# A change to a kernel

A Trainium2 kernel in raw Bass. Each change is traced through the code before it is run; then its result is given, and at the end why.

## The inputs

From the reference program:

~~~python
D_MODEL = 1024
BATCH = 1
SEQ = 256
DEPTH = 2
N_MIXERS = 4
F32 = jnp.float32
ROPE_THETA = 10000.0
DEEPNORM_ALPHA = (2.0 * DEPTH) ** 0.25
DEEPNORM_BETA = (8.0 * DEPTH) ** -0.25
LN_EPS = 1e-5
NEG_INF = -1e30
D_FF = ((8 * D_MODEL + 3 * 256 - 1) // (3 * 256)) * 256
RWKV_HEAD_DIM = 64
RWKV_HEADS = D_MODEL // RWKV_HEAD_DIM
RWKV_LORA_DECAY = 64
RWKV_LORA_ICLR = 64
RWKV_LORA_GATE = 128
RWKV_GN_EPS = 64e-5
GDN_HEAD_DIM = 128
GDN_HEADS = D_MODEL // GDN_HEAD_DIM
GDN_CONV = 4
GDN_CHUNK = 64
GDN_QKV = 3 * GDN_HEADS * GDN_HEAD_DIM
GDN_PROJ = 4 * GDN_HEADS * GDN_HEAD_DIM + 2 * GDN_HEADS
DIFF_HEADS = 8
DIFF_HEAD_DIM = D_MODEL // (2 * DIFF_HEADS)
ATTN_Q_BLOCK = 128
SWA_HEAD_DIM = 64
SWA_Q_HEADS = D_MODEL // SWA_HEAD_DIM
SWA_KV_HEADS = SWA_Q_HEADS // 8
SWA_WINDOW = 128
SWA_QKV = (SWA_Q_HEADS + 2 * SWA_KV_HEADS) * SWA_HEAD_DIM
N_META = 16
BLOCK = 128
SSD_HEADS = 8
SSD_HEAD_DIM = 64
SSD_D = SSD_HEADS * SSD_HEAD_DIM
SSD_GROUPS = 2
SSD_STATE = 64
def setup_inputs(seed=0):
    out = dict(first_inputs(seed))
    for name, value in second_inputs(seed + 1).items():
        if name != "x":
            out[name + "_2"] = value
    return out
def setup_inputs(seed=0):
    import zlib
    import numpy as np
    out = dict(_drawn_inputs(seed))
    spreads = {}
    factors = {'rwkv_w1': 8.0,
     'rwkv_w2': 8.0,
     'rwkv_a0': 5.752,
     'rwkv_k_k': 4.178,
     'rwkv_gn_g': 8.0,
     'rwkv_gn_b': 8.0,
     'gdn_norm_g': 8.0,
     'conv_b_2': 6.205,
     'd_skip_2': 8.0,
     'ssd_norm_g_2': 7.804,
     'fox_f_b_2': 27.984,
     'mla_q_norm_g_2': 8.0,
     'mla_kv_norm_g_2': 8.0}
    for name, (base, spread) in spreads.items():
        noise = np.random.default_rng([zlib.crc32(name.encode()), seed]).standard_normal(out[name].shape)
        drawn = base * np.exp(spread * noise) if base else spread * noise
        out[name] = jnp.asarray(drawn.astype(out[name].dtype))
    for name, factor in factors.items():
        out[name] = (out[name] * factor).astype(out[name].dtype)
    return out
~~~

## The kernel

This version passes the check below. Parts that the changes do not touch are left out, as marked.

~~~python
from contextlib import ExitStack
import numpy as np
import concourse.bass as bass
from concourse import mybir
ALU = mybir.AluOpType
ACT = mybir.ActivationFunctionType
F32 = mybir.dt.float32
F32R = mybir.dt.float32r
AX_X = mybir.AxisListType.X
P = 128
D = 1024
DT = D // P
SEQ = 256
# ... lines 14 to 26 left out
BANKS = 8
# ... lines 28 to 126 left out
def constants():
# ... lines 128 to 150 left out
    add("hsel8", np.concatenate([np.repeat(np.arange(8)[None, :] == j, P, 0) for j in range(8)], 1))
# ... lines 152 to 158 left out
    add("sel12", np.concatenate([np.repeat(np.arange(12)[:, None] == h, P, 1) for h in range(12)], 1))
# ... lines 160 to 178 left out
class Counts:
    def __init__(self):
        self.sent, self.taken, self.last = {}, {}, None
    def sig(self, sem):
        self.sent[sem] = self.sent.get(sem, 0) + 1
        self.last = (sem, self.sent[sem])
        return sem
    def nth(self, sem, n=1):
        self.taken[sem] = self.taken.get(sem, 0) + n
        return self.taken[sem]
def first_and_second_block(nc, stream, ada, params, consts, xin, cin, meta, out):
# ... lines 190 to 194 left out
    nv, na, ng = nc.vector, nc.scalar, nc.gpsimd
    with ExitStack() as ctx:
        def sb(name, shape):
            return ctx.enter_context(nc.sbuf_tensor(name, shape, F32))
# ... lines 199 to 216 left out
        par = sb("par", [P, PC["_n"]])
        con = sb("con", [P, CC["_n"]])
        cond = sb("cond", [P, DT])
        one = sb("one", [P, 1])
        acc = sb("acc", [P, 2, D])
        mods = sb("mods", [P, DEPTH, 48])
# ... lines 223 to 228 stand in the diff
        TOK = sb("TOK", [P, 2, 3, P])
        AZ = sb("AZ", [P, 2, 2, P])
        PP = sb("PP", [P, 4, P])
        cols = sb("cols", [P, 64])
        TC = sb("TC", [P, 3, 24])[:, :, :]
        prob_even = sb("prob_even", [P, 3, TALL])[:, :, :]
        masks = prob_even.rearrange("p a t -> p (a t)")[:, 0:CC["_all"] - CC["_n"]]
        WL = sb("WL", [P, DT, 4])[:, :, :]
        bank = [ctx.enter_context(nc.psum_tensor(f"bank{b}", [P, 512], F32)) for b in range(BANKS)]
# ... lines 238 to 249 left out
        vstep, astep, pool_step = sem("vector_step"), sem("scalar_step"), sem("pool_step")
        full = {r: [sem(f"bank{b}_full_for_{r}") for b in range(BANKS)] for r in ("vector", "scalar")}
        full_for_vector, full_for_scalar = full["vector"], full["scalar"]
        free = {r: [sem(f"bank{b}_free_by_{r}") for b in range(BANKS)] for r in ("vector", "scalar")}
# ... lines 254 to 264 left out
        v2p, a2p = sem("vector_result_for_tensor"), sem("scalar_result_for_tensor")
        v2a, a2v = sem("vector_result_for_scalar"), sem("scalar_result_for_vector")
# ... lines 267 to 291 left out
        def tl(i, j, T=SEQ, t0=0):
            return arena[:, i, j, t0:t0 + T]
        def pc(name, j=0, rows=P, width=1):
            return par[0:rows, PC[name] + j:PC[name] + j + width]
        def cm(name, w=P, off=0, rows=P, r0=0):
            return con[r0:rows, CC[name] + off:CC[name] + off + w]
        ident = cm("ident")
# ... lines 299 to 335 left out
        GRAM_BANKS = ((2, 3), (6, 7))
# ... lines 337 to 398 left out
        def _(eng):
            pe = Counts()
            prev = [None] * BANKS
            at, owed, given_back = [0], [], [0]
            def freed(b):
                r = prev[b] or "vector"
                n = pe.nth(free[r][b], 1 if prev[b] else 0)
                prev[b] = None
                return free[r][b], n
            def mm(o, l, r, start=True, stop_=True, hold=False):
                ins = nc.tensor.matmul(o, l, r, start=start, stop=stop_, skip_group_check=True)
                if owed and not hold:
                    ins.then_inc(owed.pop(0), 1)
                return ins
            def transpose_to(o, x, rows=P, hold=False):
                ins = nc.tensor.transpose(o, x, con[0:rows, CC["ident"]:CC["ident"] + rows])
# ... lines 415 to 417 left out
            def closing(b, reader):
                prev[b] = reader
                return full[reader][b]
            def told(b, reader):
                return full[reader][b]
# ... lines 423 to 527 left out
            def norm(T):
# ... lines 529 to 533 left out
                mm(bank[4][:, 0:T], cm("mean"), tl(XAS, 7, T, t0), False, True, hold=True).then_inc(told(4, "vector"), 1)
                eng.wait_ge(squared, pe.nth(squared, 8))
                mm(bank[5][:, 0:T], cm("mean"), tl(9, 7, T), False, True, hold=True).then_inc(told(5, "vector"), 1)
# ... lines 537 to 576 left out
            def row_sums(src_slot, b, reader, sel, width, wait=None):
                eng.wait_ge(*freed(b))
                for j in range(DT):
                    m = mm(bank[b][0:width, 0:SEQ], cm(sel, width, width * j), tl(src_slot, j), j == 0,
                           j == 7, hold=j == 7)
                    if j == 7:
                        m.then_inc(told(b, reader), 1)
            def spread(rows, sel, nrows, banks, close=closing):
                for j in range(DT):
                    b = banks[j // 2]
                    if j % 2 == 0:
                        eng.wait_ge(*freed(b))
                    m = mm(bank[b][:, 256 * (j % 2):256 * (j % 2) + SEQ], cm(sel, P, P * j, nrows), rows,
# ... lines 590 to 595 stand in the diff
                for f in range(DT):
                    m = mm(bank[b][:, f:f + 1], acc[:, n % 2, P * f:P * f + P], one[:, :], True, True, hold=f == 7)
                    if f == 7:
                        m.then_inc(piece_summed, 1)
                prev[b] = "vector"
            def stream_slab(a):
# ... lines 602 to 614 left out
            def sum_rows(n):
# ... lines 616 to 622 left out
                prev[6], prev[7] = None, "vector"
# ... lines 624 to 627 left out
            B4 = [0, 1, 2, 3]
            project("rwkv_k", 0, 8, 8, L[0], SEQ, B4, "scalar", ready=lerp_ready)
# ... lines 630 to 632 left out
            for k in range(8):
# ... lines 634 to 636 left out
                if k == 7:
                    m.then_inc(told(4, "scalar"), 1)
            owed.append(lerp_used)
            eng.wait_ge(lerp_ready, pe.nth(lerp_ready, 8))
            for k in range(8):
                wk = ring[:, ((at[0] - 8 + k) // BLOCKS) % RING, (at[0] - 8 + k) % BLOCKS, :]
                m = mm(bank[5][64:128, 0:SEQ], wk[:, 64:128], L[0](k), k == 0, k == 7, hold=k == 7)
                if k == 7:
                    m.then_inc(told(5, "scalar"), 1)
            owed.append(lerp_used)
            eng.wait_ge(a2p, pe.nth(a2p, 2))
            for n in range(8):
# ... lines 649 to 651 left out
                mm(bank[b][:, 0:SEQ], wk[0:64, :], small[0:64, 0, 0:SEQ], True, True, hold=True).then_inc(closing(b, "scalar"), 1)
                eng.wait_ge(*freed(b + 1))
                mm(bank[b + 1][:, 0:SEQ], wk[64:128, :], small[64:128, 0, 0:SEQ], True, True, hold=True).then_inc(closing(b + 1, "scalar"), 1)
            project("rwkv_r", 0, 8, 8, L[1], SEQ, B4, "scalar", ready=lerp_ready)
            owed.append(lerp_used)
            sum_piece(FIRST, 6, later_piece)
            project("rwkv_v", 0, 8, 8, L[0], SEQ, B4, "scalar", ready=lerp_ready)
# ... lines 659 to 661 left out
            project("g2", 0, 8, 1, lambda k: small[:, 1, 0:SEQ], SEQ, B4, "scalar", final=True)
# ... lines 663 to 665 left out
            row_sums(9, 4, "vector", "hsel", 16)
            eng.wait_ge(v2p, pe.nth(v2p))
            row_sums(3, 5, "scalar", "hsel", 16)
            eng.wait_ge(v2p, pe.nth(v2p))
# ... lines 670 to 688 left out
            def grams(g, j):
                banks = GRAM_BANKS[g]
# ... lines 691 to 828 left out
            prev[4] = None
            for c in (1, 2):
# ... lines 831 to 833 left out
                for j in range(DT):
                    for e in range(2):
# ... lines 836 to 839 left out
                        if last:
                            m.then_inc(closing(c, "vector"), 1)
# ... lines 842 to 844 left out
            for j in range(DT):
                b = B4[j % 4]
                eng.wait_ge(*freed(b))
                if j >= 4:
                    eng.wait_ge(v2p, pe.nth(v2p))
                for c in (1, 2, 3):
                    for e in range(2):
# ... lines 852 to 855 left out
                        if last:
                            m.then_inc(told(b, "vector"), 1)
            sum_rows(len(PIECES) - 2)
            eng.wait_ge(v2p, pe.nth(v2p, 4))
            row_sums(5, 4, "scalar", "hsel", 16)
# ... lines 861 to 863 left out
            spread(small[:, 0, 0:SEQ], "hselT", P, B4, told)
            eng.wait_ge(a2p, pe.nth(a2p))
            row_sums(3, 5, "vector", "hsel", 16)
# ... lines 867 to 869 left out
            eng.wait_ge(v2p, pe.nth(v2p))
            spread(small[:, 2, 0:SEQ], "hselT", P, B4)
            spread(small[:, 1, 0:SEQ], "hselT", P, B4)
            eng.wait_ge(v2p, pe.nth(v2p))
# ... lines 874 to 878 left out
            first_four("gdn", [("gdn_in", 0, n) for n in range(4)], SEQ, [told(b, "vector") for b in B4])
            prev[0:4] = ["scalar"] * 4
# ... lines 881 to 883 left out
            for k in range(8):
                c = slice(16 * k, 16 * k + 8)
                by_parts(bank[4][0:8, 0:SEQ], w_high[:, c], w_low[:, c], input_high("gdn", k, SEQ),
                         input_rest(k, SEQ), k == 0, k == 7, told(4, "scalar"))
            for k in range(8):
                c = slice(16 * k + 8, 16 * k + 16)
                by_parts(bank[5][0:8, 0:SEQ], w_high[:, c], w_low[:, c], input_high("gdn", k, SEQ),
                         input_rest(k, SEQ), k == 0, k == 7, told(5, "scalar"))
            project_by_parts("gdn", "gdn_in", 0, 20, SEQ, B4, "vector", n0=4, freed_by="scalar")
# ... lines 893 to 903 stand in the diff
                                 hold=n == 5)
                if n == 5:
                    m.then_inc(told(4, "vector"), 1)
            eng.wait_ge(v2p, pe.nth(v2p))
            gc, beta = arena[:, 9, 4, 0:SEQ], arena[:, 9, 0, 0:SEQ]
            def chunk_rows(row, cc):
# ... lines 910 to 912 left out
            def token_forms(p, hb):
                b = (4, 6, 7, 5)[hb]
                eng.wait_ge(*freed(b))
                for n, (s, c) in enumerate(((4, 0), (4, 1), (5, 0), (5, 1))):
                    m = transpose_to(bank[b][:, P * n:P * n + P], tl(s, 4 * p + hb)[:, P * c:P * c + P], hold=n == 3)
                    if n == 3:
                        m.then_inc(closing(b, "scalar"), 1)
            for p in range(2):
                for b in range(BANKS):
                    eng.wait_ge(*freed(b))
                mm(of_units(4), ident, mask64("later64").unsqueeze(1).to_broadcast([P, 8, 64]), True, False)
                for hb in range(4):
                    for cc in range(2):
                        last = hb == 3 and cc
                        m = mm(bank[4][half_rows(cc), P * hb:P * hb + P].rearrange("p (c f) -> p c f", c=2),
                               cm("sel12", 64, P * (4 * p + hb)), chunk_rows(gc, cc), False, True, hold=last)
                        if last:
                            m.then_inc(told(4, "scalar"), 1)
                for g in range(2):
                    for u in range(4):
                        h, tau = 4 * p + 2 * g + u // 2, u % 2
                        for cc in range(2):
# ... lines 935 to 938 left out
                            if last:
                                m.then_inc(told(2 + g, "vector"), 1)
                for hb in range(4):
                    for cc in range(2):
                        last = hb == 3 and cc
                        m = mm(bank[5][half_rows(cc), P * hb:P * hb + P].rearrange("p (c f) -> p c f", c=2),
                               cm("sel12", 64, P * (4 * p + hb)), chunk_rows(beta, cc), True, True, hold=last)
                        if last:
                            m.then_inc(closing(5, "vector"), 1)
                for hb in range(4):
                    b = 6 + hb // 2
                    m = mm(bank[b][:, SEQ * (hb % 2):SEQ * (hb % 2) + SEQ], cm("sel12", P, P * (4 * p + hb)), gc, True, True,
                           hold=hb % 2)
                    if hb % 2:
                        m.then_inc(told(b, "scalar"), 1)
# ... lines 954 to 969 left out
                for g in range(2):
                    b = 4 + g
                    for u in range(4):
                        for cc in range(2):
# ... lines 974 to 976 left out
                            if last:
                                m.then_inc(told(b, "vector"), 1)
                for g in range(2):
                    for u in range(4):
                        for cc in range(2):
# ... lines 982 to 984 left out
                            if last:
                                m.then_inc(told(6 + cc, "scalar"), 1)
                for c in range(4):
                    tau, cc = c // 2, c % 2
                    rows, ts = half_rows(cc), slice(64 * c, 64 * c + 64)
                    if c:
# ... lines 991 to 993 left out
                        for hb in range(4):
                            m = mm(bank[0][rows, P * hb:P * hb + P], DKEY[:, cc, hb, tau], DSTATE[:, hb], True, True,
                                   hold=hb == 3)
                            if hb == 3:
                                m.then_inc(told(0, "vector"), 1)
# ... lines 999 to 1005 left out
                    if c < 3:
                        for hb in range(4):
                            m = mm(bank[2][:, P * hb:P * hb + P], DTOK[rows, 2, hb, tau], DNEW[rows, hb, tau], True, True,
                                   hold=hb == 3)
                            if hb == 3:
                                m.then_inc(told(2, "vector"), 1)
                    for hb in range(4):
                        m = mm(bank[1][:, 64 * hb:64 * hb + 64], DNEW[rows, hb, tau],
                               GRAM[rows, hb // 2, hb % 2, tau, 0, 64:P], c == 0, True, hold=hb == 3)
# ... lines 1015 to 1024 stand in the diff
            norm(SEQ)
            T = TALL
            UA = lambda k: tl(US, k, T)
            QT = ((0, 128), (128, 128), (256, 16))
            def by_packed(o, lhs, rhs, hold):
                for i, (s0, sn) in enumerate(QT):
                    m = mm(o[:, s0:T], lhs(i, sn), rhs[0:sn, PK[i]:PK[i] + T - s0], i == 0, i == 2, hold=hold and i == 2)
                return m
            def mixer(l):
                first_four("mixer", [("mix_in", l, n) for n in range(4)], T, [told(b, "vector") for b in B4])
                prev[0:4] = ["scalar"] * 4
                eng.wait_ge(*freed(4))
                w_high, w_low = split_block(("dtf", l, 0, 0))
                for k in range(8):
                    c = slice(12 * k, 12 * k + 12)
                    by_parts(bank[4][0:12, 0:T], w_high[:, c], w_low[:, c], input_high("mixer", k, T),
                             input_rest(k, T), k == 0, k == 7, told(4, "scalar"))
                project_by_parts("mixer", "mix_in", l, 2, T, B4, "vector", n0=4, freed_by="scalar")
                project_by_parts("mixer", "mix_in", l, 13, T, B4, "scalar", n0=6)
# ... lines 1044 to 1047 left out
                for k in range(2):
                    m = mm(bank[4][:, 0:T], cm("ones"), tl(6, k, T), k == 0, k == 1, hold=k)
                    if k:
                        m.then_inc(told(4, "vector"), 1)
                mm(bank[5][:, 0:T], cm("ones"), tl(6, 2, T), True, True, hold=True).then_inc(told(5, "vector"), 1)
                project_by_parts("mixer", "kr", l, 1, T, [7], "vector", n0=1)
                left(-(-at[0] // BLOCKS))
                eng.wait_ge(v2p, pe.nth(v2p))
# ... lines 1056 to 1058 left out
                eng.wait_ge(v2p, pe.nth(v2p))
                eng.wait_ge(*freed(6))
                for i, (s0, sn) in enumerate(QT):
                    for n, row in enumerate((4, 5)):
# ... lines 1063 to 1065 left out
                        if i == 2 and n:
                            m.then_inc(told(6, "vector"), 1)
                eng.wait_ge(a2p, pe.nth(a2p))
                eng.wait_ge(v2p, pe.nth(v2p))
                for i, (s0, sn) in enumerate(QT):
                    b = (2, 3, 6)[i]
                    eng.wait_ge(*freed(b))
                    for j in range(4):
                        m = transpose_to(bank[b][0:sn, P * j:P * j + P], tl(2, j, T)[:, s0:s0 + sn], hold=j == 3)
                        if j == 3:
                            m.then_inc(closing(b, "vector"), 1)
                for i, (s0, sn) in enumerate(QT):
                    b = (7, 0, 1)[i]
                    eng.wait_ge(*freed(b))
                    for n, (s, j) in enumerate(((4, 2), (4, 3), (5, 2), (5, 3))):
                        m = transpose_to(bank[b][0:sn, P * n:P * n + P], tl(s, j, T)[:, s0:s0 + sn], hold=n == 3)
                        if n == 3:
                            m.then_inc(closing(b, "scalar"), 1)
                for g in range(2):
                    for i, (s0, sn) in enumerate(QT):
# ... lines 1086 to 1090 left out
                        if i != 1:
                            m.then_inc(closing(b, "vector"), 1)
# ... lines 1093 to 1196 left out
        def _(eng):
# ... lines 1198 to 1280 left out
            B4 = [0, 1, 2, 3]
# ... lines 1282 to 1315 left out
            act(slot(5)[:, :, 0:SEQ], slot(5)[:, :, 0:SEQ], ACT.Exp, scale=-DECAY_SCALE).then_inc(a.sig(a2v), 1)
            act(slot(9)[:, :, 0:SEQ], slot(9)[:, :, 0:SEQ], ACT.Exp, scale=DECAY_SCALE).then_inc(a.sig(a2v), 1)
            piece_rows(FIRST + PROJECTION_PIECES)
            for i in range(DT // 2):
                for g in range(2):
                    for tau in range(2):
                        b = 4 + tau
                        eng.wait_ge(full_for_scalar[b], a.nth(full_for_scalar[b]))
                        act(TOKENS[g][:, tau], bank[b][:, 0:384].rearrange("p (n f) -> p n f", n=3), ACT.Copy).then_inc(a.sig(astep), 1)
                        act(SIDES[g][:, tau, :, 0:64], bank[b][:, 384:512].rearrange("p (n f) -> p n f", n=2), ACT.Copy).then_inc(a.sig(free["scalar"][b]), 1)
# ... lines 1326 to 1339 left out
                for g in range(2):
                    for cc in (1, 0):
# ... lines 1342 to 1344 left out
                        act(halves(5), bank[b][:, 0:256].rearrange("p (c q f) -> p c q f", c=2, q=2)[:, :, 1], ACT.Copy).then_inc(a.sig(astep), 1)
                        if cc:
                            act(tl(2, j)[:, 64:P], bank[b][:, 256:320], ACT.Copy).then_inc(a.sig(free["scalar"][b]), 1)
                        else:
                            act(halves(2), bank[b][:, 256:512].rearrange("p (c h f) -> p c h f", c=2, h=2)[:, :, 0], ACT.Copy).then_inc(a.sig(a2v if j == DT - 1 else free["scalar"][b]), 1)
# ... lines 1350 to 1352 left out
            eng.wait_ge(v2a, a.nth(v2a, 4))
            act(slot(3)[:, :, 0:SEQ], slot(5)[:, :, 0:SEQ], ACT.Square).then_inc(a.sig(a2p), 1)
            eng.wait_ge(v2a, a.nth(v2a))
            act(small[0:16, 2, 0:SEQ], small[0:16, 2, 0:SEQ], ACT.Sqrt).then_inc(a.sig(a2v), 1)
# ... lines 1357 to 1363 left out
            eng.wait_ge(v2a, a.nth(v2a))
            def soft(r, T, alog):
                act(rows8(2, T, r), rows8(1, T, r), ACT.Abs).then_inc(a.sig(astep), 1)
                eng.wait_ge(*a.last)
                act(cols[0:r, 48:49], pc(alog, rows=r), ACT.Exp).then_inc(a.sig(astep), 1)
                act(rows8(2, T, r), rows8(2, T, r), ACT.Exp, scale=-1.0).then_inc(a.sig(a2v), 1)
            for n in range(24):
                b = n % 4
                if n == 3:
                    eng.wait_ge(full_for_scalar[4], a.nth(full_for_scalar[4]))
                    act(rows8(0), bank[4][0:8, 0:SEQ], ACT.Sigmoid).then_inc(a.sig(astep), 1)
                    eng.wait_ge(full_for_scalar[5], a.nth(full_for_scalar[5]))
                    act(rows8(1), bank[5][0:8, 0:SEQ], ACT.Identity, bias=pc("gdn_dtb", rows=8)).then_inc(a.sig(astep), 1)
                    eng.wait_ge(*a.last)
                    soft(8, SEQ, "gdn_alog")
                eng.wait_ge(v2a, a.nth(v2a))
                act(tl((2, 4, 5)[n // 8], n % 8), XX[:, b].rearrange("p a f -> p (a f)"), ACT.Silu).then_inc(a.sig(free["scalar"][b]), 1)
# ... lines 1381 to 1383 left out
            act(slot(8)[:, :, 0:SEQ], slot(2)[:, :, 0:SEQ], ACT.Square).then_inc(a.sig(astep), 1)
            act(slot(3)[:, :, 0:SEQ], slot(4)[:, :, 0:SEQ], ACT.Square).then_inc(a.sig(a2p), 1)
            for n in range(24, 32):
                b = n % 4
                eng.wait_ge(full_for_scalar[b], a.nth(full_for_scalar[b]))
                act(tl(6, n - 24), bank[b][:, 0:SEQ], ACT.Silu).then_inc(a.sig(free["scalar"][b]), 1)
# ... lines 1390 to 1397 stand in the diff
                    bias=rows8(4)[:, 64 * c + 63:64 * c + 64]).then_inc(a.sig(a2p if c == 3 else astep), 1)
            eng.wait_ge(ebeta_ready, 1)
            act(ebeta, cols[:, 16:32], ACT.Exp, scale=-1.0).then_inc(a.sig(a2v), 1)
            for p in range(2):
                eng.wait_ge(full_for_scalar[4], a.nth(full_for_scalar[4]))
                for u in range(8):
                    hb, tau = u // 2, u % 2
                    col = 16 + 8 * tau + 4 * p + hb
                    act(DECAY[:, hb // 2, u % 4], bank[4][:, 64 * u:64 * u + 64], ACT.Exp, bias=cols[:, col:col + 1]).then_inc(a.sig(decay_ready if u == 7 else astep), 1)
                for q in range(2):
                    eng.wait_ge(full_for_scalar[6 + q], a.nth(full_for_scalar[6 + q]))
                    act(GROW[:, 2 * q:2 * q + 2], bank[6 + q][:, :].rearrange("p (n f) -> p n f", n=2), ACT.Exp).then_inc(a.sig(grow_ready if q else astep), 1)
# ... lines 1410 to 1413 left out
                for hb in range(4):
                    b, h = (4, 6, 7, 5)[hb], 4 * p + hb
                    eng.wait_ge(full_for_scalar[b], a.nth(full_for_scalar[b]))
                    for tau in range(2):
                        by = lambda at: at[:, 8 * tau + h:8 * tau + h + 1]
                        act(DTOK[:, 1, hb, tau], bank[b][:, P * tau:P * tau + P], ACT.Copy, scale=by(ebeta)).then_inc(a.sig(astep), 1)
                        act(DTOK[:, 2, hb, tau], bank[b][:, P * tau:P * tau + P], ACT.Copy, scale=by(cols[:, 32:48])).then_inc(a.sig(astep), 1)
                    for tau in range(2):
                        act(DTOK[:, 0, hb, tau], bank[b][:, 256 + P * tau:256 + P * tau + P], ACT.Copy,
                            scale=cols[:, 8 * tau + h:8 * tau + h + 1]).then_inc(a.sig(free["scalar"][b] if tau else astep), 1)
                for cc in (0, 1):
                    eng.wait_ge(full_for_scalar[6 + cc], a.nth(full_for_scalar[6 + cc]))
                    act(DKEY[:, cc], bank[6 + cc][:, :].rearrange("p (h c f) -> p h c f", h=4, c=2), ACT.Copy).then_inc(a.sig(key_ready), 1)
                for c in range(4):
                    eng.wait_ge(full_for_scalar[1], a.nth(full_for_scalar[1]))
                    act(arena[:, 7, 4 * p:4 * p + 4, 64 * c:64 * c + 64], bank[1][:, 0:256].rearrange("p (h f) -> p h f", h=4), ACT.Copy).then_inc(a.sig(free["scalar"][1]), 1)
# ... lines 1430 to 1436 stand in the diff
            act(input_parts["ffn"][:, :, 0:META], arena[:, US, :, 0:META], ACT.Copy).then_inc(a.sig(a2g), 1)
            norm(SEQ, next_highs(3)), norm_out(3, SEQ)
            T = TALL
            QT = ((0, 128), (128, 128), (256, 16))
            def mixer(l):
                weights_high(STAGE_AT[4 + 3 * l] + 2)
                eng.wait_ge(v2a, a.nth(v2a))
                for n in range(6):
                    b = n % 4
                    if n == 3:
                        eng.wait_ge(full_for_scalar[4], a.nth(full_for_scalar[4]))
                        act(rows8(1, T, 12), bank[4][0:12, 0:T], ACT.Identity, bias=cols[0:12, 50:51], scale=cm("sign12", 1, 0, 12)).then_inc(a.sig(astep), 1)
                        eng.wait_ge(*a.last)
                        soft(12, T, f"alog{l}")
                    eng.wait_ge(v2a, a.nth(v2a))
                    act(tl(2, n, T), tl(3, 4 + b, T), ACT.Silu, bias=pc(f"conv_b{l}", n)).then_inc(a.sig(free["scalar"][b]), 1)
                    if n % 2 == 0:
                        weights_high(STAGE_AT[4 + 3 * l] + HIGHS + n // 2)
                for n in range(13):
# ... lines 1456 to 1458 left out
                    if n < 4:
                        act(tl(3, n, T), src, ACT.Silu).then_inc(a.sig(free["scalar"][b]), 1)
                    elif n < 6:
                        for e in range(2):
                            act(tl(7, 2 * (n - 4) + e, T), src, ACT.Copy, scale=cm("half_fox", 1, e)).then_inc(a.sig(free["scalar"][b] if e else astep), 1)
                    elif n < 10:
                        act(tl(4, n - 6, T), src, ACT.Copy).then_inc(a.sig(free["scalar"][b]), 1)
                    else:
                        act(tl(4, n - 6, T), src, ACT.Copy).then_inc(a.sig(free["scalar"][b]), 1)
# ... lines 1468 to 1471 left out
                eng.wait_ge(v2a, a.nth(v2a))
                act(small[:, 0:2, 0:T], small[:, 0:2, 0:T], ACT.Sqrt).then_inc(a.sig(a2v), 1)
                for n in range(2):
                    eng.wait_ge(full_for_scalar[n], a.nth(full_for_scalar[n]))
                    for e in range(2):
                        act(tl(7, 4 + 2 * n + e, T), bank[n][:, 0:T], ACT.Copy, scale=cm("half_mla", 1, e)).then_inc(a.sig(free["scalar"][n] if e else astep), 1)
                for n in range(4):
                    b = (0, 1, 4, 5)[n]
                    eng.wait_ge(full_for_scalar[b], a.nth(full_for_scalar[b]))
                    act(tl(5, n, T), bank[b][:, 0:T], ACT.Copy).then_inc(a.sig(free["scalar"][b] if n < 3 else a2p), 1)
                for i, (s0, sn) in enumerate(QT):
                    b = (7, 0, 1)[i]
                    eng.wait_ge(full_for_scalar[b], a.nth(full_for_scalar[b]))
                    act(FV[0:sn, i], bank[b][0:sn, 0:256], ACT.Copy).then_inc(a.sig(astep), 1)
                    act(MV[0:sn, i], bank[b][0:sn, 256:512], ACT.Copy).then_inc(a.sig(free["scalar"][b]), 1)
# ... lines 1487 to 1489 left out
                def exps(h):
                    for i, (q0, qn) in enumerate(QT):
                        x = prob(h)[0:qn, i, 0:q0 + qn]
                        eng.wait_ge(logits_masked, a.nth(logits_masked))
                        act(x, x, ACT.Exp, scale=-1.0, bias=least(h, i, qn), accum_out=total(h, i, qn)).then_inc(a.sig(a2v), 1)
# ... lines 1495 to 1498 left out
                def attended(p):
                    b = 6 + p % 2
                    eng.wait_ge(full_for_scalar[b], a.nth(full_for_scalar[b]))
                    act(tl(US, 4 + p, T), bank[b][:, 0:T], ACT.Copy).then_inc(a.sig(free["scalar"][b]), 1)
# ... lines 1503 to 1541 left out
        def _(eng):
# ... lines 1543 to 1732 left out
            S = lambda i: slot(i)[:, :, 0:SEQ]
# ... lines 1734 to 1749 left out
            def two(s, q, T=SEQ):
                return arena[:, s, 2 * q:2 * q + 2, 0:T]
            def pair(b, w_=512):
                return bank[b][:, 0:w_].rearrange("p (n f) -> p n f", n=2)
# ... lines 1754 to 1846 left out
            nv.tensor_scalar(small[0:16, 2, 0:SEQ], bank[5][0:16, 0:SEQ], 1.0 / 64, 64e-5, ALU.mult, ALU.add).then_inc(v.sig(v2a), 1)
            eng.wait_ge(a2v, v.nth(a2v))
            nv.reciprocal(small[0:16, 2, 0:SEQ], small[0:16, 2, 0:SEQ]).then_inc(v.sig(v2p), 1)
            modulation(len(PIECES) - 1, 7)
            for q in range(4):
                eng.wait_ge(full_for_vector[q], v.nth(full_for_vector[q]))
                nv.tensor_tensor(two(5, q), two(5, q), pair(q), ALU.mult).then_inc(v.sig(free["vector"][q]), 1)
            eng.wait_ge(*v.last)
            for j in range(DT):
                nv.tensor_scalar(tl(5, j), tl(5, j), pc("gn_g", j), pc("gn_b", j), ALU.mult, ALU.add).then_inc(v.sig(vstep), 1)
            for q in range(4):
                eng.wait_ge(full_for_vector[q], v.nth(full_for_vector[q]))
                nv.tensor_tensor(two(3, q), two(8, q), pair(q), ALU.mult).then_inc(v.sig(free["vector"][q]), 1)
            eng.wait_ge(*v.last)
            nv.tensor_tensor(S(5), S(5), S(3), ALU.add).then_inc(v.sig(vstep), 1)
            eng.wait_ge(*v.last)
            nv.tensor_tensor(S(5), S(5), arena[:, US, :, META:TALL], ALU.mult).then_inc(v.sig(v2p), 1)
# ... lines 1864 to 1875 left out
            norm(1, SEQ, v2a)
            def softplus(r, T):
                R = lambda n: arena[0:r, 9, n, 0:T]
                eng.wait_ge(a2v, v.nth(a2v))
                nv.tensor_scalar(R(3), R(2), 2.0, None, ALU.add).then_inc(v.sig(vstep), 1)
                eng.wait_ge(*v.last)
                nv.reciprocal(R(3), R(3)).then_inc(v.sig(vstep), 1)
# ... lines 1883 to 1896 left out
            def convolve(n, b, dst, T, weights, stride):
                eng.wait_ge(full_for_vector[b], v.nth(full_for_vector[b]))
                tap = lambda t: pc(weights, stride * t + n)
                nv.tensor_scalar(dst, bank[b][:, 0:T], tap(3), None, ALU.mult).then_inc(v.sig(vstep), 1)
                for s in (1, 2, 3):
                    eng.wait_ge(*v.last)
                    nv.scalar_tensor_tensor(out=dst[:, s:T], in0=bank[b][:, 0:T - s], scalar=tap(3 - s),
                                                 in1=dst[:, s:T], op0=ALU.mult, op1=ALU.add).then_inc(v.sig(v2a if s == 3 else vstep), 1)
# ... lines 1905 to 1913 left out
            eng.wait_ge(*v.last)
            nv.memset(arena[:, 9, 0], 0.0).then_inc(v.sig(vstep), 1)
            nv.memset(arena[:, 9, 4], 0.0).then_inc(v.sig(vstep), 1)
            nv.memset(small[:, 1:3], 0.0).then_inc(v.sig(vstep), 1)
            eng.wait_ge(*v.last)
            for n in range(24):
# ... lines 1920 to 1934 stand in the diff
                    nv.tensor_tensor(two(s, q), two(s, q), pair(q), ALU.mult).then_inc(v.sig(free["vector"][q]), 1)
            eng.wait_ge(full_for_vector[4], v.nth(full_for_vector[4]))
            nv.tensor_copy(cols[:, 0:16], bank[4][:, 0:16]).then_inc(v.sig(vstep), 1)
            nv.tensor_scalar(cols[:, 16:32], bank[4][:, 16:32], -1.0, None, ALU.mult).then_inc(v.sig(ebeta_ready), 1)
            nv.tensor_copy(cols[:, 32:48], bank[4][:, 32:48]).then_inc(v.sig(v2p), 1)
            eng.wait_ge(a2v, v.nth(a2v))
            nv.tensor_tensor(ebeta, ebeta, cols[:, 0:16], ALU.mult).then_inc(v.sig(ebeta_ready), 1)
            for p in range(2):
                eng.wait_ge(decay_ready, v.nth(decay_ready))
                for g in range(2):
# ... lines 1945 to 1953 left out
                    nv.scalar_tensor_tensor(out=mine[:, :, 0:64], in0=LRAW[:, g], scalar=-1.0,
                                            in1=bank[5][:, 256 * g:256 * g + 256].rearrange("p (u f) -> p u f", u=4),
                                            op0=ALU.mult, op1=ALU.mult).then_inc(v.sig(free["vector"][5] if g else vstep), 1)
# ... lines 1957 to 1974 left out
                for c in range(4):
# ... lines 1976 to 1982 left out
                    eng.wait_ge(full_for_vector[2], v.nth(full_for_vector[2]))
                    if c == 0:
                        nv.tensor_copy(DSTATE, bank[2][:, :].rearrange("p (h f) -> p h f", h=4)).then_inc(v.sig(delta_state), 1)
                        continue
                    for hb in range(4):
                        nv.scalar_tensor_tensor(out=DSTATE[:, hb], in0=DSTATE[:, hb], scalar=GROW[:, hb, 64 * c + 63:64 * c + 64],
# ... lines 1989 to 2002 stand in the diff
            residual(SEQ, lambda j: mod1[:, 1, 40 + j:41 + j])
            norm(3, SEQ)
            T = TALL
            QT = ((0, 128), (128, 128), (256, 16))
            def mixer(l):
                eng.wait_ge(*v.last)
                nv.memset(arena[:, 9, 5:7, :], 0.0).then_inc(v.sig(vstep), 1)
                eng.wait_ge(*v.last)
                nv.tensor_tensor(cols[0:12, 50:51], pc(f"dtb{l}", rows=12), cm("sign12", 1, 0, 12), ALU.mult).then_inc(v.sig(v2a), 1)
                R = lambda n: arena[0:12, 9, n, 0:T]
                for n in range(6):
                    convolve(n, n % 4, tl(3, 4 + n % 4, T), T, f"conv_w{l}", 6)
                    if n == 5:
# ... lines 2016 to 2019 left out
                        nv.tensor_tensor_scan(R(5), cm("ones", 1, 0, 12).to_broadcast([12, T]), R(6), 0.0,
# ... lines 2021 to 2024 left out
                nv.tensor_tensor(tl(4, 7, T), bank[6][:, 0:T], cm("cos", T), ALU.mult).then_inc(v.sig(free["vector"][6]), 1)
# ... lines 2026 to 2029 left out
                nv.tensor_scalar(small[:, 1, 0:T], bank[5][:, 0:T], 1.0 / 128, EPS_LN, ALU.mult, ALU.add).then_inc(v.sig(v2a), 1)
                eng.wait_ge(a2v, v.nth(a2v))
                nv.reciprocal(small[:, 0:2, 0:T], small[:, 0:2, 0:T]).then_inc(v.sig(vstep), 1)
                eng.wait_ge(*v.last)
                for k in range(3):
                    nv.scalar_tensor_tensor(out=tl(4, 4 + k, T), in0=tl(4, 4 + k, T),
                                                 scalar=pc(f"mlaq{l}", k) if k < 2 else pc(f"mlakv{l}"),
                                                 in1=small[:, k // 2, 0:T], op0=ALU.mult, op1=ALU.mult).then_inc(v.sig(v2p if k == 2 else vstep), 1)
                eng.wait_ge(full_for_vector[7], v.nth(full_for_vector[7]))
                nv.tensor_tensor(tl(8, 6, T), bank[7][:, 0:T], cm("sin", T), ALU.mult).then_inc(v.sig(free["vector"][7]), 1)
                eng.wait_ge(*v.last)
                eng.wait_ge(*cosines)
                nv.tensor_tensor(tl(4, 7, T), tl(4, 7, T), tl(8, 6, T), ALU.add).then_inc(v.sig(v2p), 1)
                eng.wait_ge(*v.last)
                eng.wait_ge(full_for_vector[2], v.nth(full_for_vector[2]))
                nv.tensor_tensor(tl(8, 6, T), bank[2][:, 0:T], cm("cos", T), ALU.mult).then_inc(v.sig(free["vector"][2]), 1)
                eng.wait_ge(full_for_vector[3], v.nth(full_for_vector[3]))
                nv.tensor_tensor(tl(8, 7, T), bank[3][:, 0:T], cm("sin", T), ALU.mult).then_inc(v.sig(free["vector"][3]), 1)
# ... lines 2048 to 2055 left out
                for i, (s0, sn) in enumerate(QT):
                    nv.tensor_copy(TC[0:sn, i, 0:12], bank[6][0:sn, 24 * i:24 * i + 12]).then_inc(v.sig(vstep), 1)
                    nv.tensor_scalar(TC[0:sn, i, 12:24], bank[6][0:sn, 24 * i + 12:24 * i + 24], -1.0, None, ALU.mult).then_inc(v.sig(v2p if i == 2 else vstep), 1)
                eng.wait_ge(*v.last)
                for i, (s0, sn) in enumerate(QT):
                    b = (2, 3, 6)[i]
                    eng.wait_ge(full_for_vector[b], v.nth(full_for_vector[b]))
                    nv.tensor_tensor(XD[0:sn, i].rearrange("p (h f) -> p h f", h=8),
                                          bank[b][0:sn, :].rearrange("p (h f) -> p h f", h=8),
                                          TC[0:sn, i, 0:8].unsqueeze(2).to_broadcast([sn, 8, 64]), ALU.mult).then_inc(v.sig(free["vector"][b]), 1)
                for g in range(2):
                    for i, (s0, sn) in enumerate(QT):
# ... lines 2068 to 2070 left out
                        nv.tensor_tensor(CB[0:sn, g, PK[i]:PK[i] + T - s0], bank[b][0:sn, o:o + T - s0],
                                         cm("until_packed", T - s0, PK[i], sn), ALU.mult).then_inc(v.sig(free["vector"][b] if i != 1 else vstep), 1)
# ... lines 2073 to 2312 left out
~~~

## The check

Each version is built for the chip and then run in the instruction-level simulator with its race detector on. The run must end, and the outputs must be finite and agree with the reference within bounds. A version can fail by a data race, a semaphore race, a deadlock, NaN or inf, wrong values, a read of memory that it has not written, or a refusal by the build. The simulator fills memory that was never written with NaN and refuses most reads of bytes that still belong to an earlier tile. The race detector takes semaphore waits and drains, with what follows from them, as order. Queue order serves between TensorE's matmuls and transposes, except in the row-tile case below; on another engine it does not order a compute instruction's write after an earlier compute instruction's read, whatever the distance. It also counts as data races, when nothing orders them, two engines on one PSUM bank and 32-partition quadrant, reads included; two matmuls from different row tiles of one tiling mode into one bank and quadrant; and two Pool instructions in which different Q7 cores both read or both write the same 16 partitions, the cores being counted from each operand's start partition. A wait on an engine's compute instruction covers its earlier compute instructions. Most reads of SBUF or PSUM bytes last written under another tensor's name are refused, padding included.

## Change 1, to the kernel above

~~~diff
--- before.py
+++ after.py
@@ -223,6 +223,7 @@
         mod1 = sb("mod1", [P, DEPTH, 48])
         lnc = sb("lnc", [P, 10, 4, DT])
         small = sb("small", [P, 3, TALL])
+        head_scale = sb("head_scale", [P, 2, DT, 2])
         silu_t = sb("silu_t", [P, 2, TALL])
         XX = sb("XX", [P, 4, 2, P])
         ZZ = sb("ZZ", [P, 4, P])
@@ -590,6 +591,24 @@
                            True, True, hold=j % 2)
                     if j % 2:
                         m.then_inc(close(b, "vector"), 1)
+            def token_sums(src_slot, b):
+                eng.wait_ge(*freed(b))
+                for h in range(DT):
+                    for c in range(2):
+                        m = mm(bank[b][:, 2 * h + c:2 * h + c + 1], tl(src_slot, h)[:, P * c:P * c + P], one[:, :],
+                               True, True, hold=h == 7 and c)
+                m.then_inc(told(b, "vector"), 1)
+            def spread_scale(i, banks):
+                for h in range(DT):
+                    b = banks[h // 2]
+                    if h % 2 == 0:
+                        eng.wait_ge(*freed(b))
+                    for c in range(2):
+                        o = SEQ * (h % 2) + P * c
+                        m = mm(bank[b][:, o:o + P], head_scale[:, i, h, c:c + 1].to_broadcast([P, P]), ident,
+                               True, True, hold=h % 2 and c)
+                    if h % 2:
+                        m.then_inc(closing(b, "vector"), 1)
             def sum_piece(n, b, ready):
                 eng.wait_ge(ready, pe.nth(ready))
                 eng.wait_ge(*freed(b))
@@ -893,11 +912,12 @@
             project_by_parts("gdn", "gdn_in", 0, 8, SEQ, B4, "scalar", n0=24)
             left(-(-at[0] // BLOCKS))
             eng.wait_ge(a2p, pe.nth(a2p))
-            row_sums(8, 4, "vector", "hsel8", 8)
-            row_sums(3, 5, "vector", "hsel8", 8)
+            token_sums(8, 4)
+            token_sums(3, 5)
             eng.wait_ge(v2p, pe.nth(v2p))
-            spread(small[:, 2, 0:SEQ], "sel12", P, B4)
-            spread(small[:, 1, 0:SEQ], "sel12", P, B4)
+            spread_scale(0, B4)
+            eng.wait_ge(v2p, pe.nth(v2p))
+            spread_scale(1, B4)
             eng.wait_ge(a2p, pe.nth(a2p))
             for n, (row, c) in enumerate(((0, 0), (0, 1), (4, 0), (4, 1), (5, 0), (5, 1))):
                 m = transpose_to(bank[4][:, 8 * n:8 * n + 8], arena[0:8, 9, row, P * c:P * c + P], rows=8,
@@ -1015,10 +1035,10 @@
                         if hb == 3:
                             m.then_inc(closing(1, "scalar"), 1)
             eng.wait_ge(a2p, pe.nth(a2p))
-            row_sums(8, 5, "vector", "hsel8", 8)
+            token_sums(8, 5)
             eng.wait_ge(v2p, pe.nth(v2p))
-            spread(small[:, 2, 0:SEQ], "sel12", P, B4)
-            eng.wait_ge(v2p, pe.nth(v2p))
+            spread_scale(0, B4)
+            eng.wait_ge(v2p, pe.nth(v2p, 4))
             out_projection("gdn_out", 0, 8, lambda k: tl(7, k), SEQ)
             norm(SEQ)
             ffn("ffn_in", "ffn_in", "ffn_out", 1, SEQ, FT)
@@ -1390,8 +1410,9 @@
                 if n % 2 == 0 and HIGHS + n // 2 < STAGE_SLABS["gdn"]:
                     weights_high(STAGE_AT[1] + HIGHS + n // 2)
             eng.wait_ge(v2a, a.nth(v2a))
-            act(small[0:8, 2, 0:SEQ], small[0:8, 2, 0:SEQ], ACT.Sqrt).then_inc(a.sig(astep), 1)
-            act(small[0:8, 1, 0:SEQ], small[0:8, 1, 0:SEQ], ACT.Sqrt).then_inc(a.sig(a2v), 1)
+            act(head_scale[:, 0], head_scale[:, 0], ACT.Sqrt).then_inc(a.sig(a2v), 1)
+            eng.wait_ge(v2a, a.nth(v2a))
+            act(head_scale[:, 1], head_scale[:, 1], ACT.Sqrt).then_inc(a.sig(a2v), 1)
             for c in range(4):
                 t = slice(64 * c, 64 * c + 64)
                 act(rows8(5)[:, t], rows8(4)[:, t], ACT.Exp, scale=-1.0,
@@ -1430,7 +1451,7 @@
             eng.wait_ge(*a.last)
             act(slot(8)[:, :, 0:SEQ], slot(7)[:, :, 0:SEQ], ACT.Square).then_inc(a.sig(a2p), 1)
             eng.wait_ge(v2a, a.nth(v2a))
-            act(small[0:8, 2, 0:SEQ], small[0:8, 2, 0:SEQ], ACT.Sqrt).then_inc(a.sig(a2v), 1)
+            act(head_scale[:, 0], head_scale[:, 0], ACT.Sqrt).then_inc(a.sig(a2v), 1)
             first_highs(2)
             norm(SEQ), norm_out(2, SEQ)
             ffn(2, SEQ)
@@ -1920,15 +1941,16 @@
                 convolve(n, n % 4, XX[:, n % 4].rearrange("p a f -> p (a f)"), SEQ, "gdn_conv", 24)
                 if n == 5:
                     decay_rows()
-            eng.wait_ge(full_for_vector[4], v.nth(full_for_vector[4]))
-            nv.tensor_scalar(small[0:8, 2, 0:SEQ], bank[4][0:8, 0:SEQ], 1.0, 1e-6, ALU.mult, ALU.add).then_inc(v.sig(vstep), 1)
-            eng.wait_ge(full_for_vector[5], v.nth(full_for_vector[5]))
-            nv.tensor_scalar(small[0:8, 1, 0:SEQ], bank[5][0:8, 0:SEQ], 1.0, 1e-6, ALU.mult, ALU.add).then_inc(v.sig(v2a), 1)
+            for i in range(2):
+                eng.wait_ge(full_for_vector[4 + i], v.nth(full_for_vector[4 + i]))
+                nv.tensor_scalar(head_scale[:, i], bank[4 + i][:, 0:16].rearrange("p (h c) -> p h c", c=2), 1.0, 1e-6,
+                                 ALU.mult, ALU.add).then_inc(v.sig(v2a), 1)
             eng.wait_ge(a2v, v.nth(a2v))
-            nv.reciprocal(small[0:8, 2, 0:SEQ], small[0:8, 2, 0:SEQ]).then_inc(v.sig(vstep), 1)
+            nv.reciprocal(head_scale[:, 0], head_scale[:, 0]).then_inc(v.sig(vstep), 1)
             eng.wait_ge(*v.last)
-            nv.tensor_scalar(small[0:8, 2, 0:SEQ], small[0:8, 2, 0:SEQ], P ** -0.5, None, ALU.mult).then_inc(v.sig(vstep), 1)
-            nv.reciprocal(small[0:8, 1, 0:SEQ], small[0:8, 1, 0:SEQ]).then_inc(v.sig(v2p), 1)
+            nv.tensor_scalar(head_scale[:, 0], head_scale[:, 0], P ** -0.5, None, ALU.mult).then_inc(v.sig(v2p), 1)
+            eng.wait_ge(a2v, v.nth(a2v))
+            nv.reciprocal(head_scale[:, 1], head_scale[:, 1]).then_inc(v.sig(v2p), 1)
             for s in (2, 4):
                 for q in range(4):
                     eng.wait_ge(full_for_vector[q], v.nth(full_for_vector[q]))
@@ -1989,14 +2011,18 @@
                                                 in1=bank[2][:, P * hb:P * hb + P], op0=ALU.mult,
                                                 op1=ALU.add).then_inc(v.sig(delta_state if hb == 3 else vstep), 1)
             eng.wait_ge(full_for_vector[5], v.nth(full_for_vector[5]))
-            nv.tensor_scalar(small[0:8, 2, 0:SEQ], bank[5][0:8, 0:SEQ], 1.0 / P, 1e-6, ALU.mult, ALU.add).then_inc(v.sig(v2a), 1)
-            eng.wait_ge(a2v, v.nth(a2v))
-            nv.reciprocal(small[0:8, 2, 0:SEQ], small[0:8, 2, 0:SEQ]).then_inc(v.sig(v2p), 1)
+            nv.tensor_scalar(head_scale[:, 0], bank[5][:, 0:16].rearrange("p (h c) -> p h c", c=2), 1.0 / P, 1e-6,
+                             ALU.mult, ALU.add).then_inc(v.sig(v2a), 1)
+            for q in range(4):
+                nv.scalar_tensor_tensor(out=two(7, q), in0=two(7, q), scalar=pc("gdn_norm"), in1=two(6, q),
+                                        op0=ALU.mult, op1=ALU.mult).then_inc(v.sig(vstep), 1)
+                if q == 0:
+                    eng.wait_ge(a2v, v.nth(a2v))
+                    nv.reciprocal(head_scale[:, 0], head_scale[:, 0]).then_inc(v.sig(v2p), 1)
             for q in range(4):
                 eng.wait_ge(full_for_vector[q], v.nth(full_for_vector[q]))
-                nv.tensor_tensor(two(7, q), two(7, q), pair(q), ALU.mult).then_inc(v.sig(free["vector"][q]), 1)
-            eng.wait_ge(*v.last)
-            nv.scalar_tensor_tensor(out=S(7), in0=S(7), scalar=pc("gdn_norm"), in1=S(6), op0=ALU.mult, op1=ALU.mult).then_inc(v.sig(v2p), 1)
+                eng.wait_ge(vstep, v.sent[vstep])
+                nv.tensor_tensor(two(7, q), two(7, q), pair(q), ALU.mult).then_inc(v.sig(v2p), 1)
             residual(SEQ, lambda j: mod1[:, 1, 16 + j:17 + j])
             norm(2, SEQ)
             ffn(2, SEQ)
~~~

### Trace

1. The hunks in order.
- New SBUF tensor `head_scale`, `[P, 2, DT, 2]` float32: 2·8·2·4 = 128 bytes per partition.
- New tensor-queue helpers. `token_sums` writes 16 columns of one bank and signals `told`. `spread_scale` writes four banks and signals `closing(b, "vector")`.
- Query/key norm on the tensor queue: `row_sums`/`spread` replaced, with a second `v2p` wait between the spreads. Banks 4, 5 and 0 to 3.
- Output norm on the tensor queue: `token_sums(8, 5)`, `spread_scale(0, B4)`, and the wait before `out_projection` becomes `pe.nth(v2p, 4)`.
- Scalar: two `Sqrt` with two `v2a` waits and two `a2v`; the later single `Sqrt` moves to `head_scale[:, 0]`.
- Vector, query/key norm: statistics from banks 4 and 5, two `v2a`, two `a2v` waits, two `v2p`.
- Vector, output norm: the gain and gate multiply moves ahead of the scale. The last four multiplies signal `v2p` instead of `free["vector"][q]`.

2. Space: growth is 128 bytes per partition before any padding. That is small, and the total cannot be formed from the printed lines.

3. `token_sums` arithmetic. At h=0, c=0 the stationary operand is `tl(8, 0)[:, 0:128]` (K=128 features, M=128 tokens), moving `one` is `[128, 1]`, and the output is column 0. At h=3, c=1 it is column 7; at h=7, c=1 column 15. Each column holds one head's sum for 128 tokens. Every matmul starts its own group. By the Trainium skill's PSUM page, starting a group clears status bits over the bank but not data, and nothing accumulates here, so all 16 columns survive. `sum_piece` already uses `one` the same way, earlier on this queue. `hold` is true only at h=7, c=1, so the final matmul carries just the `told` increment.

4. `spread_scale` arithmetic. The stationary operand is a `[P, 1]` column repeated 128 times along the free dimension; partitions still come from dim 0. The moving operand is `ident`. Output[m, n] = sum over k of s[k]·I[k, n] = s[n], the token's scale on every partition. For h=0 the offsets are 0 and 128 of bank 0; for h=3, 256 and 384 of bank 1; for h=7, 256 and 384 of bank 3. `pair(q)` and `two(s, q)` read heads 2q and 2q+1 in this layout. Values and indices agree.

5. Do the query/key handshakes balance? Vector writes `head_scale[:, 0]` (v2a), then `[:, 1]` (v2a). Scalar waits v2a, `Sqrt` (a2v), waits v2a, `Sqrt` (a2v). Vector waits a2v, reciprocal, waits `*v.last`, scales (v2p), waits a2v, reciprocal (v2p). The tensor queue waits v2p, spreads 0, waits v2p, spreads 1. That is two sent and two taken on each of v2a, a2v and v2p. Each in-place update sits behind a wait on the previous writer.

6. Banks 4 and 5 now span all four quadrants rather than one. Can the first `token_sums` meet an earlier scalar read? `eng.wait_ge(a2p, pe.nth(a2p))` precedes it and covers the scalar reads at n=3. Can the transposes into bank 4 meet the vector's statistics read? The first v2p comes from a vector instruction after both statistics reads, and the tensor queue takes it before the transposes. Closed.

7. Banks 0 to 3 in this part: `spread_scale(0, B4)` closes each with reader "vector". The multiply for s=2 sends `free["vector"][q]`, which `freed(b)` in `spread_scale(1, B4)` takes. The s=4 multiply sends another, which `for b in range(BANKS): eng.wait_ge(*freed(b))` takes at p=0. Each `closing` has one free increment.

8. Output norm, data order. Vector waits `full_for_vector[5]`, which follows `token_sums(8, 5)`, itself behind the a2p of `act(slot(8)..., slot(7)..., ACT.Square)`. So the early in-place write of `two(7, q)` cannot overtake that square's read of slot 7. `head_scale[:, 0]` is rewritten only after vector waited on the full signals of both earlier spreads, so those matmul reads are finished. `eng.wait_ge(vstep, v.sent[vstep])` covers all four gain multiplies, and the reordered product is algebraically unchanged.

9. Output norm, v2p count. The reciprocal at q=0 sends one, taken by the wait before `spread_scale(0, B4)`. The four final multiplies send four, taken by `pe.nth(v2p, 4)`. Balanced.

10. Output norm, bank release. `spread_scale(0, B4)` runs `m.then_inc(closing(b, "vector"), 1)`, and `closing` sets `prev[b] = reader`. Afterwards `prev[0]` to `prev[3]` are "vector". The next `freed(b)` computes `n = pe.nth(free[r][b], 1 if prev[b] else 0)` and raises the expected `free["vector"][b]` by one. Who sends that increment? The removed line ended in `v.sig(free["vector"][q])`. The new line is `nv.tensor_tensor(two(7, q), two(7, q), pair(q), ALU.mult).then_inc(v.sig(v2p), 1)`. Nothing in the changed block replaces it.

11. Is the difference neutralised? With `told`, `prev[b]` would stay None after `freed`, and no free increment would be owed; the receptance block's first `spread(..., told)` takes that form. `spread_scale` has no such parameter. No printed line between it and `out_projection` resets `prev[0:4]`. The v2p wait does order the vector's reads before reuse, but it does not raise the free semaphore.

12. Numbers: let bank 0's `free["vector"]` have k increments sent and k taken before the last spread. Its next `freed(0)` asks for k+1 while the vector has sent k. Any later bank 0 release by the vector would follow its read of a later result in bank 0. That result is produced by matmuls behind this very wait. Vector then waits for the full signal, and the tensor queue for the free one. The body of `out_projection` is left out, so the exact waiting line is not visible. The protocol of one free per closing held for the removed line, and later users of B4 such as `first_four` and the mixer's `eng.wait_ge(*freed(b))` go through the same counters.

13. Weighing. The query/key part closes in values, order and counts. The output norm closes in data order, but its four bank releases are missing while `closing` still records them as owed. This is independent of schedule: the tensor queue is forecast to stop at the first `freed` on banks 0 to 3 after the final spread, most likely at `out_projection`, with the other engines stuck behind it. What remains uncertain is whether hidden code overwrites `prev` before any such wait. The forecast is a deadlock.

Verdict before the run: it deadlocks (chance of passing: 7 in 100).

### Result

The version deadlocked.

~~~text
DeadlockException: Deadlock detected!
simulate(): machine quiescent with 14 timeline(s) still parked — deadlock:
  Core 0: PE is stuck at I-6727 (EventSemaphore, just before kernel.py:410): bank1_free_by_vector (Sem146) is 7 and must be >= 8. Everything found on this core that adds to it has run; DVE I-20590 (TensorTensor, kernel.py:1957) is the last in program order.
  Core 0: DVE is stuck at I-20809 (TensorTensor, kernel.py:1572): bank3_full_for_vector (Sem132) is 53 and must be >= 54. PE I-6728 (Matmult, kernel.py:
~~~

## Trying a fix

Step 10 found it. `bank1_free_by_vector` stays at 7, last raised by the query/key multiply at line 1957, while the tensor queue wants the eighth. The output norm's `v.sig(v2p)` replaced that release. The repair restores it and makes the tensor queue wait on all four.

~~~diff
--- before.py
+++ after.py
@@ -1039,5 +1039,6 @@
             eng.wait_ge(v2p, pe.nth(v2p))
             spread_scale(0, B4)
-            eng.wait_ge(v2p, pe.nth(v2p, 4))
+            for b in B4:
+                eng.wait_ge(free["vector"][b], pe.taken[free["vector"][b]] + 1)
             out_projection("gdn_out", 0, 8, lambda k: tl(7, k), SEQ)
             norm(SEQ)
@@ -2023,5 +2024,5 @@
                 eng.wait_ge(full_for_vector[q], v.nth(full_for_vector[q]))
                 eng.wait_ge(vstep, v.sent[vstep])
-                nv.tensor_tensor(two(7, q), two(7, q), pair(q), ALU.mult).then_inc(v.sig(v2p), 1)
+                nv.tensor_tensor(two(7, q), two(7, q), pair(q), ALU.mult).then_inc(v.sig(free["vector"][q]), 1)
             residual(SEQ, lambda j: mod1[:, 1, 16 + j:17 + j])
             norm(2, SEQ)
~~~

Each multiply raises its bank's free count to the value that the next `freed(b)` asks for. The new waits read `pe.taken` without raising it, so `prev` and the counts enter `out_projection` as before the change, and all four products are finished. On `v2p` the four increments and four takes vanish together. The remaining risk is a second fault behind the deadlock, such as a race in the earlier gain multiply or a value outside the bounds. Chance of passing: 88 in 100.

The patched version passed the check.

The run confirms the missing release and, with it, the change's other counts together; no hunk was tested alone, and the patched version was not run on a chip. The patch cures the fault. It gives up one part of the change, the `v2p` signal on the last multiplies, but keeps the early gain multiply and the wait for all four products. Closing these banks with `told` in the last `spread_scale(0, B4)` would be another place to mend. It needs a parameter like the `close` of `spread`, since the query/key calls must keep `closing`.

## Why change 1 failed

The rule comes from the code's counters: every bank closed through `closing` needs one increment of that reader's free semaphore for the tensor queue's next `freed` of the bank to pass, unless the code first changes `prev[b]`, as `prev[4] = None` or `freed_by="scalar"` does, and orders the reuse by another wait. Before the change the multiply on `pair(q)` sent it, and the gain multiply behind it carried `v2p`.

A chip would be harmed too (not run): the same semaphore wait can never be met, which the Trainium skill's page on debugging hangs lists as a usual cause.

The trace in hindsight. The forecast was right, and by the real cause. Step 10 decided it, and it holds, as does step 11. The arithmetic of step 12, k sent and k+1 asked, is what the message shows for bank 1 as 7 and 8.

Step 12 used bank 0 as its example, whereas the reported bank is 1; the message does not say how bank 0 fared. Steps 12 and 13 rested on the left-out body of `out_projection` for the place of the stop, and said so. The result settles the open doubt: hidden code does not clear `prev[1]` before such a wait. The patched version supports the other closings. It does not test step 9's count of four on `v2p`, because the patch takes those four increments and their take out together.

To carry over. When a consumer's completion signal is moved from a per-buffer release semaphore to a shared one, check that the producer's bookkeeping no longer counts the old release as owed, as well as that the data are still ordered.
